# A change to a kernel

A Trainium2 kernel in Tile. Each change is traced through the code before it is run; then its result is given, and at the end why.

## The inputs

From the reference program:

~~~python
D_MODEL = 1024
BATCH = 1
SEQ = 1024
DEPTH = 1
GM_WIDTH = D_MODEL
GM_GROUPS = 8
GM_GROUP_DIM = GM_WIDTH // GM_GROUPS
GM_CHUNK = 128
SSM_D_INNER = 2 * D_MODEL
SSM_HEAD_DIM = 64
SSM_HEADS = SSM_D_INNER // SSM_HEAD_DIM
SSM_GROUPS = 8
SSM_HEADS_PER_GROUP = SSM_HEADS // SSM_GROUPS
SSM_STATE = 128
SSM_CONV = 4
SSM_CHUNK = 128
SSM_CONV_DIM = SSM_D_INNER + 2 * SSM_GROUPS * SSM_STATE
N_BRANCH = 2
SPLITS = (
    GM_WIDTH,
    2 * GM_WIDTH,
    3 * GM_WIDTH,
    3 * GM_WIDTH + SSM_D_INNER,
    3 * GM_WIDTH + SSM_D_INNER + SSM_CONV_DIM,
    3 * GM_WIDTH + SSM_D_INNER + SSM_CONV_DIM + SSM_HEADS,
    3 * GM_WIDTH + SSM_D_INNER + SSM_CONV_DIM + SSM_HEADS + D_MODEL,
)
N_IN = 3 * GM_WIDTH + SSM_D_INNER + SSM_CONV_DIM + SSM_HEADS + N_BRANCH * D_MODEL
EPS = 1e-6
kernel_name = "hybrid_gmlp_ssd_gated_merge"
_drawn_inputs = setup_inputs
def setup_inputs(seed: int = 0) -> dict:
    key = jax.random.key(seed)
    ks = jax.random.split(key, 24)
    nrm = jax.random.normal
    L, D = DEPTH, D_MODEL
    dt0 = jnp.exp(jax.random.uniform(ks[10], (L, SSM_HEADS), minval=np.log(1e-3), maxval=np.log(1e-1)))
    return {
        "x": nrm(ks[0], (BATCH, SEQ, D), jnp.float32),
        "c": nrm(ks[1], (BATCH, D), jnp.float32),
        "ada_w": nrm(ks[2], (L, D, 3 * D), jnp.float32) * D ** -0.5,
        "ada_b": 0.01 * nrm(ks[3], (L, 3 * D), jnp.float32),
        "norm_w": 1.0 + 0.1 * nrm(ks[4], (L, D), jnp.float32),
        "w_in": nrm(ks[5], (L, D, N_IN), jnp.float32) * D ** -0.5,
        "gm_ln_w": 1.0 + 0.1 * nrm(ks[6], (L, GM_WIDTH), jnp.float32),
        "gm_ln_b": 0.01 * nrm(ks[7], (L, GM_WIDTH), jnp.float32),
        "gm_ws": nrm(ks[8], (L, GM_GROUPS, GM_CHUNK, GM_CHUNK), jnp.float32) * GM_CHUNK ** -0.5,
        "gm_bs": 1.0 + 0.1 * nrm(ks[9], (L, GM_GROUPS, GM_CHUNK), jnp.float32),
        "conv_w": nrm(ks[11], (L, SSM_CONV, SSM_CONV_DIM), jnp.float32) * SSM_CONV ** -0.5,
        "conv_b": 0.01 * nrm(ks[12], (L, SSM_CONV_DIM), jnp.float32),
        "dt_bias": dt0 + jnp.log(-jnp.expm1(-dt0)),
        "a_log": jnp.log(jax.random.uniform(ks[13], (L, SSM_HEADS), minval=1.0, maxval=16.0)),
        "d_skip": 1.0 + 0.1 * nrm(ks[14], (L, SSM_HEADS), jnp.float32),
        "ssm_norm_w": 1.0 + 0.1 * nrm(ks[15], (L, SSM_D_INNER), jnp.float32),
        "w_proj_a": nrm(ks[16], (L, GM_WIDTH, D), jnp.float32) * GM_WIDTH ** -0.5,
        "w_proj_b": nrm(ks[17], (L, SSM_D_INNER, D), jnp.float32) * SSM_D_INNER ** -0.5,
        "w_out": nrm(ks[18], (L, D, D), jnp.float32) * D ** -0.5,
        "final_norm_w": 1.0 + 0.1 * nrm(ks[19], (D,), jnp.float32),
    }
def setup_inputs(seed=0):
    import zlib
    import numpy as np
    out = dict(_drawn_inputs(seed))
    spreads = {}
    factors = {'ada_b': 5.493,
     'gm_ln_w': 3.422,
     'gm_ln_b': 39.527,
     'conv_b': 24.003,
     'd_skip': 20.294,
     'gm_bs': 2.72}
    for name, (base, spread) in spreads.items():
        noise = np.random.default_rng([zlib.crc32(name.encode()), seed]).standard_normal(out[name].shape)
        drawn = base * np.exp(spread * noise) if base else spread * noise
        out[name] = __import__('jax').numpy.asarray(drawn.astype(out[name].dtype))
    for name, factor in factors.items():
        out[name] = (out[name] * factor).astype(out[name].dtype)
    return out
~~~

## The kernel

This version passes the check below. Parts that the changes do not touch are left out, as marked.

~~~python
from contextlib import ExitStack
import concourse.bass as bass
import concourse.tile as tile
from concourse import mybir
from concourse._compat import with_exitstack
from concourse.masks import make_identity
F32 = mybir.dt.float32
F32R = mybir.dt.float32r
I32 = mybir.dt.int32
AF = mybir.ActivationFunctionType
ALU = mybir.AluOpType
PSUM = bass.MemoryType.PSUM
DRAM = bass.MemoryType.DRAM
P = 128
D = 1024
S = 1024
KT = D // P
NCH = S // P
NG = 8
HPG = 4
NH = 32
HD = 64
# ... lines 23 to 27 left out
COL_GA, COL_GB = 9248, 10272
@with_exitstack
def hybrid_kernel(
    ctx: ExitStack,
    tc: tile.TileContext,
    x, c, ada_w, ada_b, norm_w, w_in, gm_ln_w, gm_ln_b, gm_ws, gm_bs, conv_w, conv_b,
    dt_bias, a_log, d_skip, ssm_norm_w, w_proj_a, w_proj_b, w_out, final_norm_w,
# ... lines 35 to 41 stand in the diff
    w_proj_a, w_proj_b, w_out = w_proj_a[0], w_proj_b[0], w_out[0]
    dram = ctx.enter_context(tc.tile_pool(name="dram", bufs=1, space=DRAM))
    def dt_(shape, name):
        return dram.tile(shape, F32, name=name, tag=name)
    acs_d = dt_([NG, 4, HPG, 256], "acs_d")
    rs_d = [dt_([1, S], f"rs_d{g}") for g in range(NG)]
    v_d = dt_([NG, P, NCH * P], "v_d")
    ya_d = [dt_([P, S], f"ya_d{g}") for g in range(NG)]
    mt_d = [dt_([P, S], f"mt_d{g}") for g in range(NG)]
    yb_d = [dt_([P, S], f"yb_d{n}") for n in range(2 * NG)]
    wo_d = [dt_([P, D], f"wo_d{k}") for k in range(KT)]
    th_d = dt_([2 * D, S], "th_d")
    dt_d = dt_([2 * NH, S], "dt_d")
    wb_d = [dram.tile([P, 5, 2, 512], F32, name=f"wb_d{k}", tag=f"wb_d{k}") for k in range(KT)]
    s_d = [dt_([P, 4, 6, 256], f"s_d{g}") for g in range(NG)]
    const = ctx.enter_context(tc.tile_pool(name="const", bufs=1))
    def cst(shape, name, dt=F32):
        return const.tile(shape, dt, name=name, tag=name)
    pin = tc.keep_in_program_order
    def mm(acc, l, r, first=True, last=True):
        pin(PE.matmul(acc, l, r, start=first, stop=last))
    def tp(dst, src, idn):
        pin(PE.transpose(dst, src, idn))
    def f32(t):
        return t.bitcast(F32)
# ... lines 67 to 73 stand in the diff
    G.memset(ones, 1.0)
    tri = cst([P, P], "tri")
    G.affine_select(out=tri, in_=ones, compare_op=ALU.is_ge, fill=0.0, base=0,
                    pattern=[[1, P]], channel_multiplier=-1)
    nhalf = cst([P, NCH], "nhalf")
    V.memset(nhalf, -0.5)
    def rsqrt(dst, v, tmp):
        V.tensor_scalar(dst.bitcast(I32), v.bitcast(I32), -0.5, float(0x5F3759DF),
                        op0=ALU.mult, op1=ALU.add)
        for _ in range(3):
            V.tensor_mul(tmp, dst, dst)
            V.scalar_tensor_tensor(tmp, tmp, -0.5, v, op0=ALU.mult, op1=ALU.mult)
            V.scalar_tensor_tensor(dst, tmp, 1.5, dst, op0=ALU.add, op1=ALU.mult)
# ... lines 87 to 91 left out
    dskt = cst([P, 16], "dskt")
    dsk = cst([P, NH], "dsk")
    sc = cst([P, KT], "sc")
    dthq = cst([P, NCH * NH], "dthq")
    dde = cst([P, NCH * NH], "dde")
    nacs = cst([P, NCH * NH], "nacs")
    cd = cst([P, NCH * NH], "cd")
    ssq = cst([P, NG * NCH], "ssq")
# ... lines 100 to 104 left out
    hpool = tc.tile_pool(name="hpool", bufs=1, reuse_waits="tile")
    hp = hpool.__enter__()
    BN = ("b11", "t1", "t2", "b22", "t3", "b21", "t4")
    bop = {}
    for nm in BN:
        bop[nm] = [[hp.tile([P, 512], F32R, name=f"{nm}{v}{k}", tag=f"{nm}{v}{k}") for k in range(4)] for v in "hl"]
    KS = (0, 4, 1, 5, 2, 6, 3, 7)
    W0 = 288
    NB0 = 3
    ps0 = tc.tile_pool(name="ps0", bufs=1, space=PSUM)
    psum0 = ps0.__enter__()
# ... lines 116 to 118 left out
    def last_split(nm):
        hi, lo, t = bop[nm][0][3], bop[nm][1][3], hfs[{"t1": (3, 0), "t2": (7, 1), "t3": (3, 1), "t4": (7, 0)}[nm]]
        pin(A.copy(hi, t))
        pin(V.tensor_sub(lo, t, f32(hi)))
    w4pool = tc.tile_pool(name="w4pool", bufs=1, side="right", reuse_waits="tile")
    w4p = w4pool.__enter__()
# ... lines 125 to 127 left out
    with tc.tile_pool(name="p0", bufs=1, reuse_waits="tile") as p0:
        pxs = {(0, 0): ax("px0_0", "px")}
# ... lines 130 to 132 left out
        xt = [p0.tile([P, D], F32, name=f"x{t}", tag=f"x{t}") for t in range(NCH)]
# ... lines 134 to 150 left out
        at = 0
        for src, n in [(c, 8), (norm_w, 8), (ada_b, 24)]:
# ... lines 153 to 161 left out
        def load_w0(n):
            k = KS[n]
            raw = p0.tile([P, W0], F32, name=f"w0r{n}", tag="w0r", bufs=2)
# ... lines 165 to 168 left out
        def split_w0(n):
            raw, wd, hi, lo = wk[n]
# ... lines 171 to 183 left out
        at = 0
        for src, n in [(conv_b, 32), (ssm_norm_w, 16), (gm_ln_w, 8), (gm_ln_b, 8)]:
# ... lines 186 to 199 left out
        def matvec(n):
# ... lines 201 to 205 left out
            row = p0.tile([P, 256], F32, name=f"row{n}", tag="row", bufs=2)
            pin(V.tensor_copy(row, pm[:, 0:256]) if n == 0 else A.copy(row, pm[:, 0:256]))
            mds[n] = row
        def modulation(n):
            k, pm, row = KS[n], pms[n], mds[n]
# ... lines 211 to 217 left out
        def transposes(n, h):
            k = KS[n]
            px = pxs[n, h] if n + h == 0 else ax(f"px{n}_{h}", "px")
# ... lines 221 to 223 left out
        def rows_of_h(n, h):
            k, md, px = KS[n], mds[n], pxs[n, h]
# ... lines 226 to 271 left out
        def first_products(n):
            raw, wd, wh, wl = wk[n]
# ... lines 274 to 333 left out
        def small_parameters():
# ... lines 335 to 339 left out
            for hh in range(2):
                part = slice(hh * HD, (hh + 1) * HD)
                pin(V.tensor_copy(dskt[part, :], dsk.rearrange("p (i h) -> p i h", h=2)[part, :, hh]))
# ... lines 343 to 349 left out
        for n in range(KT):
            todo = prepare(n + 1) if n + 1 < KT else {}
            for at, _ in enumerate(first_products(n), 1):
                if at == 1 and n + 2 < KT:
                    load_aw(n + 2)
                    load_w0(n + 2)
                if at == 1 and n == 1:
                    load(dtb, dt_bias.to_broadcast([P, NH]))
                    load(abc, a_log.to_broadcast([P, NH]))
                    load(dsk, d_skip.to_broadcast([P, NH]))
# ... lines 360 to 363 left out
                if at == 2 and 0 < n < KT - 1:
# ... lines 365 to 367 left out
    wpool = tc.tile_pool(name="wpool", bufs=1, reuse_waits="tile")
    wp = wpool.__enter__()
    wspool = tc.tile_pool(name="wspool", bufs=1, reuse_waits="tile")
    wsp = wspool.__enter__()
    gmpool = tc.tile_pool(name="gmpool", bufs=1, side="right", reuse_waits="tile")
    gm = gmpool.__enter__()
    gxpool = tc.tile_pool(name="gxpool", bufs=1, side="right", reuse_waits="tile")
    gx = gxpool.__enter__()
    def first_gate(i):
        sg = wide(f"sg{i}")
        for h in range(2):
            A.activation(sg[:, h * 512 : (h + 1) * 512], accs[i][h], AF.Tanh, scale=0.5)
        later(1 + i, store, th_d[(i - 1) * P : i * P, :], sg)
    def first_dt():
        dtt = wide("dtt")[0 : 2 * NH, :]
        for h in range(2):
            pin(V.tensor_copy(dtt[:, h * 512 : (h + 1) * 512], accs[0][h][0 : 2 * NH, :]))
        later(2, store, dt_d, dtt)
    def bank(name):
        if pairs_done:
            pairs_done.append(name)
            if len(pairs_done) % 4 == 2:
                return psum.tile([P, 512], F32, name=name, tag="px", bufs=2)
        return psum.tile([P, 512], F32, name=name, tag="bk", bufs=6)
    tasks = []
    slot = [0]
    def later(delay, f, *a):
        tasks.append((slot[0] + delay, f, a))
    def run_tasks():
        slot[0] += 1
        due = [t for t in tasks if t[0] <= slot[0]]
        for t in due:
            tasks.remove(t)
            t[1](*t[2])
    def wt(name, tag, bufs, dt=F32R):
        return (wsp if tag == "ws" else wp).tile([P, 512], dt, name=name, tag=tag, bufs=bufs)
    def pair_weights(name, c1, c2, pinned=False, parts_later=False):
        a = {}
        for nm, col, k0 in (("11", c1, 0), ("21", c2, 0), ("22", c2, 4), ("12", c1, 4)):
# ... lines 407 to 409 left out
        s1, s2, s4 = (wt(f"s{i}{name}", "ws", 8, F32) for i in (1, 2, 4))
        s3 = a["21"]
        parts = {"p1": a["11"], "p5": s1, "p6": s2, "p3": s4, "p2": a["12"], "p7": s3, "p4": a["22"]}
        ops = {}
        def parts_of(*nms):
            for nm in nms:
                if nm not in ops:
                    ops[nm] = wt(f"{nm}{name}h", "wh", 8), wt(f"{nm}{name}l", "wl", 8)
                (hi, lo), t, keep = ops[nm], parts[nm], pin if pinned or parts_later else lambda i: i
                keep(A.copy(hi, t))
                keep(V.tensor_sub(lo, t, f32(hi)))
        if pinned:
            for nm in parts:
                ops[nm] = wt(f"{nm}{name}h", "wh", 8), wt(f"{nm}{name}l", "wl", 8)
# ... lines 424 to 427 left out
            pin(V.tensor_sub(s2, s1, a["11"]))
# ... lines 429 to 432 left out
            def stage(n):
                if n == 0:
                    pin(V.tensor_sub(s4, a["12"], s2))
# ... lines 436 to 440 left out
                elif n == 2:
# ... lines 442 to 444 left out
                    seconds.extend(pair_weights(*todo[1][:3], parts_later=True))
# ... lines 446 to 452 left out
        else:
            V.tensor_add(s1, s3, a["22"])
            V.tensor_sub(s2, s1, a["11"])
            V.tensor_sub(s4, a["12"], s2)
            V.tensor_sub(s3, a["11"], s3)
            if parts_later:
                return ops, parts_of
            parts_of("p1", "p5", "p6", "p3", "p2", "p7", "p4")
        return ops
    def product(ps, l, bn, first=True):
        (lh, ll), (rh, rl) = l, bop[bn]
        for n, (lw, r) in enumerate(((lh, rh), (lh, rl), (ll, rh))):
            for k in range(4):
                pin(PE.matmul(ps, lw[:, k * P : (k + 1) * P], r[k], start=first and n + k == 0,
                              stop=n == 2 and k == 3, skip_group_check=not first))
        run_tasks()
    pending, pairs_done = [], []
    def pair(name, ops, done1, done2, after=None, whole=False):
        keep = pin if name in first_c1 and not p2r else lambda i: i
        after = after or (lambda n: None)
        def out(f, *a):
            with tc.high_priority():
                keep(f(*a))
        def p2():
            pz = bank(f"z{name}")
            product(pz, ops["p2"], "b21")
            out(V.tensor_add, c1[:, 0:512], c1[:, 0:512], pz)
        px = psum.tile([P, 512], F32, name=f"x{name}", tag="px", bufs=2)
        product(px, ops["p1"], "b11")
        c1 = first_c1.pop(name) if name in first_c1 else wide(f"c1{name}")
        out(A.copy, c1[:, 0:512], px)
        after(0)
        py = bank(f"y{name}")
# ... lines 486 to 488 left out
        out(A.copy, p5, py)
        after(1)
        if pending:
            pending.pop()()
        product(px, ops["p6"], "t2", False)
        out(A.copy, c1[:, 512:1024], px)
# ... lines 495 to 502 left out
        product(px, ops["p7"], "t3", False)
        c2 = c2 or wide(f"c2{name}")
        out(V.tensor_add, c2[:, 512:1024], p5, px)
# ... lines 506 to 509 left out
        def p4():
            product(px, ops["p4"], "t4", False)
            out(A.copy, c2[:, 0:512], px)
# ... lines 513 to 515 left out
        else:
            pending.append(p4)
# ... lines 518 to 520 left out
    bst = gx.tile([P, NCH, NG, 6], F32, name="bst", tag="bst")
    mv = gx.tile([P, NCH, 2], F32, name="mv", tag="mv")
    vr = gx.tile([P, 3, NCH], F32, name="vr", tag="vr")
    def dt_part1():
# ... lines 525 to 529 left out
        later(2, dt_part1a, dtt, sm1, sm2)
    def dt_part1a(dtt, sm1, sm2):
        v3 = lambda t: t.rearrange("p (a b) -> p a b", a=NCH)
        bc = lambda t: t.unsqueeze(1).to_broadcast([P, NCH, NH])
        n = NCH * NH
# ... lines 535 to 541 left out
        A.activation(e, e, AF.Exp, scale=-1.0)
# ... lines 543 to 557 left out
    def dt_part1d(e, pl, dtr, dth, adt):
        v3 = lambda t: t.rearrange("p (a b) -> p a b", a=NCH)
        bc = lambda t: t.unsqueeze(1).to_broadcast([P, NCH, NH])
        V.scalar_tensor_tensor(pl, pl, 1.0, e, op0=ALU.add, op1=ALU.mult)
        V.tensor_scalar(dtr, dtr, 0.0, 0.5, op0=ALU.max, op1=ALU.mult)
# ... lines 563 to 594 left out
        G.affine_select(out=wsn, in_=wsn, compare_op=ALU.is_ge, fill=0.0, base=0,
                        pattern=[[0, NG], [-1, P]], channel_multiplier=1)
# ... lines 597 to 665 left out
    def wb_sums(i):
        raw = wbr.pop(i)
# ... lines 668 to 704 left out
    def mix(g):
# ... lines 706 to 708 left out
        for q in range(2):
# ... lines 710 to 713 left out
            V.scalar_tensor_tensor(
                ya[:, q * 512 : (q + 1) * 512].rearrange("p (a b) -> p a b", a=4),
                pm.rearrange("p (a b) -> p a b", a=4), lnw[:, g : g + 1],
                bsb[:, gs].unsqueeze(1).to_broadcast([P, 4, P]), op0=ALU.mult, op1=ALU.add)
# ... lines 718 to 723 left out
    def u_done(g):
        def done(cu):
            A.activation(cu, cu, AF.Gelu_apprx_tanh)
            V.tensor_mul(cu, cu, vns[g])
            store(ya_d[g], cu)
        return done
    def conv_done(i, g, r):
        def done(cc):
            ac = wide(f"ac{i}")
            A.activation(ac, cc, AF.Identity, scale=conv_wt[:, 3, i : i + 1], bias=conv_bt[:, i : i + 1])
            for s in (1, 2, 3):
                V.scalar_tensor_tensor(ac[:, s:], cc[:, : S - s], conv_wt[:, 3 - s, i : i + 1], ac[:, s:],
                                       op0=ALU.mult, op1=ALU.add)
            A.activation(ac, ac, AF.Silu)
            store(s_d[g][:, :, r, :], ac.rearrange("p (s t) -> p s t", s=4))
        return done
    def z_done(g, j):
        def done(cz):
            A.activation(cz, cz, AF.Silu)
            store(s_d[g][:, :, 4 + j, :], cz.rearrange("p (s t) -> p s t", s=4))
        return done
    def gate_done(i):
        def done(cg):
            A.activation(cg, cg, AF.Tanh, scale=0.5)
            store(th_d[i * P : (i + 1) * P, :], cg)
# ... lines 749 to 752 left out
    for g in range(0, NG, 2):
        jobs.append((f"v{g}", COL_V + g * P, COL_V + (g + 1) * P, v_done(g), v_done(g + 1), None))
    convs = []
    for g in range(NG):
        convs.append((f"cb{g}", COL_XBC + (24 + g) * P, COL_XBC + (16 + g) * P,
                      conv_done(24 + g, g, 0), conv_done(16 + g, g, 1), None))
        convs.append((f"x{g}", COL_XBC + 2 * g * P, COL_XBC + (2 * g + 1) * P,
                      conv_done(2 * g, g, 2), conv_done(2 * g + 1, g, 3), None))
    light = []
    for g in range(NG):
        light.append((f"z{g}", COL_Z + 2 * g * P, COL_Z + (2 * g + 1) * P, z_done(g, 0), z_done(g, 1), None))
    gpairs = []
    for i in range(2, 16, 2):
        gpairs.append((f"g{i}", gcol(i), gcol(i + 1), gate_done(i), gate_done(i + 1), None))
    for g in range(NG):
        jobs.append(convs.pop(0))
        jobs.append((f"uz{g}", COL_ZG + g * P, COL_U + g * P, zg_done(g), u_done(g), g))
    light = [p for q in zip(light, gpairs[:5] + [None] * 3) for p in q if p]
    while convs:
        jobs.append(convs.pop(0))
        for _ in range(1 if len(convs) in (1, 4, 7) else 2):
            jobs.append(light.pop(0))
    tail = gpairs[5:]
    def fac(t, g, s):
        return t.rearrange("p (c h) -> p c h", h=NH)[:, 2 * s : 2 * s + 2, HPG * g : HPG * (g + 1)]
    NSET = 5
# ... lines 779 to 785 stand in the diff
            nstep[0] += 1
            pool, b = (p2r, 2) if n < 2 else (p2q, NSET - 2)
            dcy = pool.tile([P, HPG, 2, P], F32, name=f"dcy{nm}", tag="dcy", bufs=b)
            load(dcy.rearrange("p h i l -> p (h i l)"),
                 acs_d[g, s].rearrange("h t -> (h t)").unsqueeze(0).to_broadcast([P, HPG * 256]))
            sl = pool.tile([P, 6, 256], F32, name=f"sl{nm}", tag="sl", bufs=b)
            load(sl, s_d[g][:, s])
            if n < 2:
                ea = p2r.tile([P, 2, 256], F32, name=f"ea{nm}", tag="ea", bufs=2)
            else:
# ... lines 796 to 802 stand in the diff
                             dcy.rearrange("p (j e) i l -> p e j (i l)", e=2)[hh * HD : (hh + 1) * HD, hh], AF.Exp)
# ... lines 804 to 814 stand in the diff
            for i in range(2):
                tsl = slice(i * P, (i + 1) * P)
                mm(pc[:, i * P : (i + 1) * P], sl[:, 1, tsl], sl[:, 0, tsl])
# ... lines 818 to 839 stand in the diff
                    j, hh = h // 2, h % 2
# ... lines 841 to 897 stand in the diff
        def squares(self, yz, sq, keep=lambda i: i):
            for j in range(2):
                keep(A.activation(sq[j], yz[:, j], AF.Square))
            keep(G.tensor_add(sq[0], sq[0], sq[1]))
        def post2(self, q, sq):
            g = self.g
# ... lines 904 to 909 stand in the diff
                c8 = slice(g * NCH, (g + 1) * NCH)
# ... lines 911 to 923 stand in the diff
    done_f, done_d = [0], [0]
    def fetch(n):
        while done_f[0] < min(n, len(order)):
            g, s = order[done_f[0]]
            groups[g].fetch(s)
            done_f[0] += 1
    def decays(n):
        while done_d[0] < min(n, len(order)):
            g, s = order[done_d[0]]
            groups[g].decay(s)
            done_d[0] += 1
    def start_ssd():
        fetch(2)
        for n in range(2):
            later(3 + 5 * n, decays, n + 1)
            g, s = order[n]
            later(13 + n, groups[g].prep, s)
# ... lines 941 to 943 left out
    later(216, dt_part1)
    later(9, mix_weights)
    for i in range(4):
        later(145 + 14 * i, gate_part, [2 * i, 2 * i + 1])
    yas, was, war, ya_raw, ya_tags = [], {}, {}, {}, {}
    room = [f"{nm}{v}{k}" for nm in BN for v in "hl" for k in range(4)]
    def take(name, tag=None, dt=F32R):
        return hp.tile([P, 512], dt, name=name, tag=tag or room.pop(0))
    def ring(n):
        return [room.pop(0) for _ in range(n)], [0]
    def turn(r, name, dt=F32R):
        tags, at = r
        at[0] += 1
        return take(name, tags[(at[0] - 1) % len(tags)], dt)
    def ya_load(k):
        ya_tags[k] = tags = [room.pop(0) for _ in range(4)]
        yh, yl = ([take(f"y{v}{k}{i}", tags[2 * n + i]) for i in range(2)] for n, v in enumerate("hl"))
# ... lines 961 to 963 left out
    def ya_operand(k):
        yh, yl = ya_raw[k]
        for i in range(2):
            pin(A.copy(yh[i], f32(yl[i])))
            pin(V.tensor_sub(yl[i], f32(yl[i]), f32(yh[i])))
        yas.append((yh, yl))
    war_r, wah_r, wal_r = [], [], []
    def wa_load(dd):
        war[dd] = []
        for i in range(2):
            wr = turn(war_r[0], f"wa{dd}_{i}", F32)
            load(wr.rearrange("p (k c) -> p k c", k=4),
# ... lines 976 to 987 stand in the diff
            ya_load(1)
        elif n == 1:
            for r, c in ((war_r, 2), (wah_r, 2), (wal_r, 2)):
                r.append(ring(c))
            wa_load(0)
            more = [room.pop(0) for _ in range(2)]
            room.extend(more)
# ... lines 995 to 997 left out
        if n == 4:
            for k in range(2):
                ya_operand(k)
            wa_block(0)
# ... lines 1002 to 1004 left out
    held, seconds, fold = [], [], []
    NPRE = 20
    pre = None
    ops = pair_weights(*todo[0][:3], pinned=True)
    ps0.__exit__(None, None, None)
    ps1 = tc.tile_pool(name="ps1", bufs=1, space=PSUM, reuse_waits="tile")
    psum = ps1.__enter__()
    p2r = None
    for n, (name, _, _, d1, d2, g) in enumerate(todo):
        if n == 4:
            later(5, stats)
        if n == NPRE:
            gxpool.__exit__(None, None, None)
            prepool = tc.tile_pool(name="prepool", bufs=1, side="right", reuse_waits="tile")
            pre = prepool.__enter__()
            fold.append(pre.tile([P, NH], F32, name="fold", tag="fold"))
            wb_load(0)
            for i in range(len(quarters)):
                later(2 + 43 * i // 10, wb_quarter, i)
        if n == len(jobs):
            while tasks:
                run_tasks()
            prepool.__exit__(None, None, None)
            gmpool.__exit__(None, None, None)
            w4pool.__exit__(None, None, None)
            p2rpool = tc.tile_pool(name="p2r", bufs=1, side="right", reuse_waits="tile")
            p2r = p2rpool.__enter__()
            w4[:] = [p2r, 4]
            first_c1[name] = wide(f"c1{name}")
        if 0 < n < len(todo) - 1:
            nxt = pair_weights(*todo[n + 1][:3])
        if n + 2 == len(todo):
            wspool.__exit__(None, None, None)
            p2xpool = tc.tile_pool(name="p2x", bufs=1, side="right", reuse_waits="tile")
            p2x = p2xpool.__enter__()
            start_ssd()
        if g is not None:
            later(1 if g else 3, mix, g)
            if g + 1 < NG:
                later(7, mix_load, g + 1)
        if n + 1 == len(todo):
            pair(name, ops, lambda t: held.append((d1, t)), lambda t: held.append((d2, t)), beside, True)
        else:
            pair(name, ops, d1, d2, ops.get("after"), n in (3, len(jobs) - 1))
        ops = nxt if n else seconds[0]
    wpool.__exit__(None, None, None)
    p2qpool = tc.tile_pool(name="p2q", bufs=1, side="right", reuse_waits="tile")
    p2q = p2qpool.__enter__()
    def proj_a():
        for dd in range(KT):
            if dd + 2 < KT:
                wa_load(dd + 2)
            ths, pms = [], []
            for h in range(2):
                th = turn(tha_r, f"tha{dd}_{h}", F32)
                load(th, th_d[dd * P : (dd + 1) * P, h * 512 : (h + 1) * 512])
                ths.append(th)
                pms.append(bank(f"pma{dd}_{h}"))
            for k in range(KT):
                wh, wl = was[dd][k // 4]
                yh, yl = yas[k]
                ks = slice(k % 4 * P, (k % 4 + 1) * P)
                for n, (lw, r) in enumerate(((wh, yh), (wh, yl), (wl, yh))):
                    for h in range(2):
# ... lines 1069 to 1084 stand in the diff
    while tasks:
        run_tasks()
    pairs_done.append("")
    for k in (6, 7):
        ya_operand(k)
    decays(3)
    for f, t in held:
        f(t)
    decays(4)
    fill = proj_a()
    left = [3 * KT * KT]
    def draw(n):
        for _ in range(n):
            left[0] -= next(fill, 1) is None
    def item(f, s):
        with tc.high_priority():
            f(s)
        run_tasks()
# ... lines 1103 to 1125 stand in the diff
        return [psb.tile([P, 512], F32, name=f"{name}{j}", tag=f"b{c}{j}") for j in range(4)]
    big_r = [0]
    def big(name, dt=F32):
        pool, tag, b = ((p2r, "dcy", 2), (p2q, "dcy", 3), (p2q, "dcy", 3), (p2q, "dcy", 3), (p2r, "w4", 4),
                        (p2r, "w4", 4), (p2r, "dcy", 2), (p2r, "w4", 4), (p2r, "w4", 4))[big_r[0] % 9]
        big_r[0] += 1
        return pool.tile([P, S], dt, name=name, tag=tag, bufs=b)
    tags_of = {}
    def slot_tile(name, dt=F32):
        tag = room.pop(0)
        t = hp.tile([P, 512], dt, name=name, tag=tag)
        tags_of[name] = tag
        return t
    def give(name):
        room.append(tags_of.pop(name))
    n_gate = [0]
    def gate_slot(name):
        n_gate[0] += 1
        pool, tag, b = ((p2x, "xd", 3), (p2x, "xe", 3), (p2r, "ea", 2), (p2x, "xd", 3), (p2x, "xe", 3), (p2x, "xd", 3),
                        (p2x, "xe", 3), (p2r, "ea", 2))[n_gate[0] % 8]
        return pool.tile([P, 512], F32, name=name, tag=tag, bufs=b)
    first, rest = room[:3], room[10:21]
    del room[10:21], room[:3]
    rb_r, bh_r, bl_r = (([first[n]] + [rest.pop(0) for _ in range(c)], [0]) for n, c in enumerate((3, 4, 4)))
    yt, rbs = {}, {}
    def y_load(n, h):
        hs = slice(h * 512, (h + 1) * 512)
        if n % 2 == 0:
            rbs[n // 2, h] = rb = turn(rb_r, f"rb{n}_{h}", F32)
            load(rb, rs_d[n // 2][:, hs].to_broadcast([P, 512]))
        yt[n, h] = t = slot_tile(f"yn{n}_{h}")
        load(t, yb_d[n][:, hs])
    def y_norm(n, h):
        t = yt[n, h]
        V.scalar_tensor_tensor(t, t, snw[:, n : n + 1], rbs[n // 2, h], op0=ALU.mult, op1=ALU.mult)
    units = [(nm, k) for nm in ("p1", "p2", "p5", "p3", "p6", "p7", "p4") for k in range(KT)]
    aops, bops, raws = {}, {}, {}
    fresh = {"p1": (0, 0), "p2": (KT, 0), "p5": (0, 1), "p3": (KT, 1)}
    def loads(u):
        nm, k = units[u]
        if nm in fresh:
# ... lines 1167 to 1169 left out
        if nm in WB:
            load(f32(t), wb_d[k][:, WB[nm]])
        else:
            raws[u] = raw = gate_slot(f"{nm}r{k}")
            n = k if nm == "p1" else KT + k
            load(raw, w_proj_b[n * P : (n + 1) * P, 0:512])
    def operands(u):
        nm, k = units[u]
        if nm in fresh:
# ... lines 1179 to 1181 left out
        b21, b22 = yt.get((KT + k, 0)), yt.get((KT + k, 1))
# ... lines 1183 to 1185 left out
        elif nm == "p6":
            V.tensor_sub(b12, b22, b12)
            give(f"yn{KT + k}_1")
# ... lines 1189 to 1191 left out
        keep = pin if u < 4 else lambda i: i
        keep(A.copy(hi, t))
        keep(V.tensor_sub(lo, t, f32(hi)))
        bops[u] = hi, lo
        if nm not in WB:
            a, raw = aops[u], raws.pop(u)
            keep(A.copy(a[:, 0], raw))
            keep(V.tensor_sub(a[:, 1], raw, f32(a[:, 0])))
        if nm == "p6":
            V.tensor_sub(b21, b21, b12)
        elif nm == "p7":
            give(f"yn{k}_0")
            give(f"yn{k}_1")
        elif nm == "p4":
            give(f"yn{KT + k}_0")
    def multiply(u, ps):
        nm, k = units[u]
        first = nm in ("p1", "p2", "p5")
        a, (bh, bl) = aops.pop(u), bops.pop(u)
        for j in range(4):
            js = slice(j * P, (j + 1) * P)
            for n, (v, r) in enumerate(((0, bh), (0, bl), (1, bh))):
                pin(PE.matmul(ps[j], a[:, v, js], r, start=first and n + k == 0, stop=n == 2 and k == KT - 1,
                              skip_group_check=not first))
    gates = {}
    def gate_load(b, h):
        hs = slice(h * 512, (h + 1) * 512)
        th, ma = gate_slot(f"tg{b}_{h}"), gate_slot(f"ma{b}_{h}")
        load(th, th_d[(KT + b) * P : (KT + b + 1) * P, hs])
        load(ma, mt_d[b][:, hs])
# ... lines 1222 to 1224 left out
    def m_slot(name):
        if m_sl:
            if not places:
                pool, b = m_sl.pop(0)
                t = pool.tile([P, 3, 512], F32R, name=f"m{name}", tag="sl", bufs=b)
                places.extend(t[:, i] for i in range(3))
            return places.pop(0)
        return places.pop(0) if places else slot_tile(name, F32R)
    m_sl = [(p2r, 2), (p2q, 3), (p2q, 3), (p2q, 3), (p2r, 2)]
    GATES = {"p5": (0, 0), "p6": (0, 1), "p7": (4, 1), "p4": (4, 0)}
    def merged(b, h, c, name):
        th, ma = gates.pop((b, h))
        V.scalar_tensor_tensor(th, th, 1.0, c, op0=ALU.add, op1=ALU.mult)
        V.tensor_add(th, th, ma)
        hi, lo = m_slot(f"mh{b}_{h}"), m_slot(f"ml{b}_{h}")
        if name:
            give(name)
        A.copy(hi, th)
# ... lines 1243 to 1248 left out
        if u + LEAD < len(units):
            operands(u + LEAD)
    for u in range(LOAD):
        loads(u)
        if u > 1:
            operands(u - 2)
    draw(left[0] + 1)
    room.extend(tag for k in (KT - 2, KT - 1) for tag in ya_tags[k])
    for tags, _ in (war_r[0], wah_r[0], wal_r[0], tha_r, y1_r, ym_r):
        room.extend(tags)
    ps1.__exit__(None, None, None)
    ps3 = tc.tile_pool(name="ps3", bufs=1, space=PSUM, reuse_waits="tile")
    psb = ps3.__enter__()
    wo, wor = {}, {}
    KO = (4, 5, 6, 7, 0, 1, 2, 3)
    def wo_load(k):
        wor[k] = [[slot_tile(f"wo{v}{k}_{c}", F32R) for v in "hl"] for c in range(2)]
        for c in range(2):
            load(f32(wor[k][c][1]), wo_d[k][:, c * 512 : (c + 1) * 512])
    def wo_parts(k):
        for hi, lo in wor[k]:
            A.copy(hi, f32(lo))
            V.tensor_sub(lo, f32(lo), f32(hi))
        wo[k] = wor.pop(k)
    psx = psy = None
    sums, more = [], []
    for u, (nm, k) in enumerate(units):
        if k == 0:
            if nm == "p1":
                psy = banks("yp2", "y")
                psx = banks("x", "x")
                rows_bank[0] = lambda name: psy[int(name[2:]) - 6]
            elif nm == "p5":
                psy = banks(f"y{nm}", "y")
            elif nm == "p6":
                room.extend(rb_r[0])
            ps = psy if nm in ("p2", "p5", "p3") else psx
# ... lines 1286 to 1292 stand in the diff
            n = k // 2 + (4 if nm == "p4" else 0)
            kept = 2 * (16 - len(mhl)) - len(places) - 3 * len(m_sl)
            if len(room) >= 4 + kept and len(wor) + len(wo) < KT:
                wo_load(KO[len(wor) + len(wo)])
        if nm == "p4" and k % 2 and wor:
            wo_parts(next(iter(wor)))
        if k % 2 and more and nm not in ("p2", "p5"):
            merged(*more.pop(0))
        if k == KT - 1:
            for j in range(4):
                with tc.high_priority():
                    if nm == "p1":
                        t = slot_tile(f"c11_{j}")
                        A.copy(t, psx[j])
                        more.append((j, 0, t, f"c11_{j}"))
                    elif nm == "p2":
                        V.tensor_add(more[j][2], more[j][2], psy[j])
                    elif nm in ("p5", "p3"):
                        t = slot_tile(f"{nm}_{j}")
                        A.copy(t, psy[j])
                        sums.append(t)
                    elif nm == "p6":
                        V.tensor_add(sums[4 + j], sums[4 + j], psx[j])
                        more.append((j, 1, sums[4 + j], f"p3_{j}"))
                    elif nm == "p7":
                        V.tensor_add(sums[j], sums[j], psx[j])
                        more.append((4 + j, 1, sums[j], f"p5_{j}"))
                    elif nm == "p4":
                        merged(4 + j, 0, psx[j], None)
    room.extend(bh_r[0] + bl_r[0])
# ... lines 1323 to 1327 left out
    ps3.__exit__(None, None, None)
    ps4 = ctx.enter_context(tc.tile_pool(name="ps4", bufs=1, space=PSUM, reuse_waits="tile"))
# ... lines 1330 to 1333 left out
    def inv_root(sq):
        y, t, v = sq[:, 2:3], sq[:, 3:4], sq[:, 1:2]
        V.tensor_scalar(t, sq[:, 0:1], 1.0 / D, EPS, op0=ALU.mult, op1=ALU.add)
        V.tensor_scalar(y.bitcast(I32), t.bitcast(I32), -0.5, float(0x5F3759DF), op0=ALU.mult, op1=ALU.add)
        V.tensor_scalar_mul(v, t, -0.5)
        for _ in range(3):
            V.scalar_tensor_tensor(t, y, y, v, op0=ALU.mult, op1=ALU.mult)
            V.scalar_tensor_tensor(y, t, 1.5, y, op0=ALU.add, op1=ALU.mult)
        return y
    def out_product(ps, t, k, c, cs):
        tsl = slice(t % 4 * P, (t % 4 + 1) * P)
        for a, b in ((0, 0), (0, 1), (1, 0)):
            mm(ps, mhl[k, t // 4][a][:, tsl], wo[k][c][b][:, cs], k == KO[0] and a + b == 0, k == KO[-1] and a == 1)
    xrs = {}
    def ask_x(t):
        xrs[t] = p2q.tile([P, S], F32, name=f"xr{t}", tag="dcy", bufs=3)
        load(xrs[t], x[t * P : (t + 1) * P, :])
    tiles = [4, 5, 6, 7, 0, 1, 2, 3]
# ... lines 1352 to 1360 left out
    for n, t in enumerate(tiles):
# ... lines 1362 to 1365 left out
        r = p2r.tile([P, S], F32, name=f"r{t}", tag="dcy", bufs=2)
        sq = dthq[:, 4 * n : 4 * n + 4]
        last = n == NCH - 1
# ... lines 1369 to 1403 left out
def kernel(**inputs):
# ... lines 1405 to 1411 left out
    for name in _INS:
        a = _np.ascontiguousarray(inputs[name])
        arrays[f"in_{name}_dram"] = a
        args.append(nc.dram_tensor(f"in_{name}_dram", a.shape, _mybir.dt.from_np(a.dtype), kind="ExternalInput").ap())
    for i, (shape, dtype) in enumerate(_OUTS):
        dt = _mybir.dt.from_np(_np.dtype(dtype))
        args.append(nc.dram_tensor(f"out_{i}_dram", shape, dt, kind="ExternalOutput").ap())
# ... lines 1419 to 1423 left out
~~~

## The check

Each version is built for the chip and then run in the instruction-level simulator with its race detector on. The run must end, and the outputs must be finite and agree with the reference within bounds. A version can fail by a data race, a semaphore race, a deadlock, NaN or inf, wrong values, a read of memory that it has not written, or a refusal by the build. The simulator fills memory that was never written with NaN and refuses most reads of bytes that still belong to an earlier tile. Tile gives a tile its slot at its first write; tiles of one tag take their slots in the order in which the code first writes them, while other ready work may be reordered; a deadlock over slots is found when the kernel is built.

## Change 1, to the kernel above

~~~diff
--- before.py
+++ after.py
@@ -35,7 +35,16 @@
     out,
 ):
     nc = tc.nc
-    V, A, G, PE = nc.vector, nc.scalar, nc.gpsimd, nc.tensor
+    hand = [False]
+    class Engine:
+        def __init__(self, e):
+            self.e = e
+        def __getattr__(self, name):
+            f = getattr(self.e, name)
+            if not hand[0]:
+                return f
+            return lambda *a, **k: tc.keep_in_program_order(f(*a, **k))
+    V, A, G, PE = Engine(nc.vector), Engine(nc.scalar), Engine(nc.gpsimd), nc.tensor
     ctx.enter_context(nc.allow_non_contiguous_dma(reason="small parameter vectors"))
     x, out = x[0], out[0]
     ada_w, w_in, gm_ws, gm_bs = ada_w[0], w_in[0], gm_ws[0], gm_bs[0]
@@ -67,7 +76,7 @@
     def load(dst, src):
         pin(nc.sync.dma_start(dst, src))
     def store(dst, src):
-        nc.scalar.dma_start(dst, src)
+        A.dma_start(dst, src)
     ident = cst([P, P], "ident")
     make_identity(nc, ident)
     ones = cst([P, P], "ones")
@@ -779,7 +788,8 @@
     nstep, nst = [0], [0]
     class Group:
         def __init__(self, g):
-            self.g, self.pre, self.st, self.yz, self.y = g, {}, None, {}, {}
+            self.g, self.pre, self.st, self.nxt, self.yz, self.y = g, {}, None, None, {}, {}
+            self.raw, self.xs, self.bn = {}, {}, {}
         def fetch(self, s):
             g, nm = self.g, f"{self.g}_{s}"
             n = nstep[0] % NSET
@@ -796,7 +806,9 @@
                 ea = turn(ea_r, f"ea{nm}", F32).rearrange("p (j t) -> p j t", j=2)
             self.pre[s] = (sl, dcy, ea)
         def decay(self, s):
-            g = self.g
+            self.decay_rows(s)
+            self.decay_exps(s)
+        def decay_rows(self, s):
             sl, dcy, ea = self.pre[s]
             for hh in range(2):
                 A.activation(ea[hh * HD : (hh + 1) * HD],
@@ -804,11 +816,17 @@
             d8 = dcy.rearrange("p h i l -> p (h i) l")
             G.affine_select(out=d8, in_=d8, compare_op=ALU.is_ge, fill=-1e30, base=0,
                             pattern=[[0, 2 * HPG], [1, P]], channel_multiplier=-1)
-            sub = fac(nacs, g, s)
+        def decay_exps(self, s):
+            dcy = self.pre[s][1]
+            sub = fac(nacs, self.g, s)
             for i in range(2):
                 for h in range(HPG):
                     A.activation(dcy[:, h, i, :], dcy[:, h, i, :], AF.Exp, bias=sub[:, i, h : h + 1])
         def prep(self, s):
+            self.prep_products(s)
+            self.prep_b(s)
+            self.prep_xe(s)
+        def prep_products(self, s):
             g, nm = self.g, f"{self.g}_{s}"
             sl, dcy, ea = self.pre[s]
             px, pc = bank(f"px{nm}"), bank(f"pc{nm}")
@@ -818,22 +836,35 @@
                 tp(pc[:, 256 + i * P : 256 + (i + 1) * P], sl[:, 1, tsl], ident)
                 tp(px[:, i * 256 : i * 256 + P], sl[:, 2, tsl], ident)
                 tp(px[:, i * 256 + P : i * 256 + 256], sl[:, 3, tsl], ident)
-            x4 = px.rearrange("p (i h w) -> p i h w", i=2, h=HPG)
-            xs = []
-            for v, f in (("xd", dthq), ("xe", dde)):
-                t = p2x.tile([P, 512], F32, name=f"{v}{nm}", tag=v, bufs=3)
-                V.tensor_tensor(t.rearrange("p (i h w) -> p i h w", i=2, h=HPG), x4,
-                                fac(f, g, s).unsqueeze(3).to_broadcast([P, 2, HPG, HD]), op=ALU.mult)
-                xs.append(t)
             d3 = dcy.rearrange("p h i l -> p h (i l)")
             V.tensor_tensor(d3, d3, pc[:, 0:256].unsqueeze(1).to_broadcast([P, HPG, 256]), op=ALU.mult)
-            bn = p2x.tile([P, 256], F32, name=f"bn{nm}", tag="bn", bufs=3)
-            A.copy(bn, pc[:, 256:512])
-            self.pre[s] = (sl, dcy, bn, xs[0], xs[1], ea)
+            self.raw[s] = px, pc
+            self.xs[s] = [self.weighted(s, "xd", dthq)]
+        def weighted(self, s, v, f):
+            t = p2x.tile([P, 512], F32, name=f"{v}{self.g}_{s}", tag=v, bufs=3)
+            four = lambda t: t.rearrange("p (i h w) -> p i h w", i=2, h=HPG)
+            V.tensor_tensor(four(t), four(self.raw[s][0]),
+                            fac(f, self.g, s).unsqueeze(3).to_broadcast([P, 2, HPG, HD]), op=ALU.mult)
+            return t
+        def prep_b(self, s):
+            self.bn[s] = bn = p2x.tile([P, 256], F32, name=f"bn{self.g}_{s}", tag="bn", bufs=3)
+            A.copy(bn, self.raw[s][1][:, 256:512])
+        def prep_xe(self, s):
+            self.xs[s].append(self.weighted(s, "xe", dde))
+        def state(self, name):
+            k = nst[0] % 5
+            nst[0] += 1
+            if k < 2:
+                return st_home[:, k * 256 : (k + 1) * 256]
+            pool, b = ((p2x, 1), (p2q, 2), (p2q, 2))[k - 2]
+            return pool.tile([P, 256], F32, name=name, tag="st", bufs=b)
+        def decayed(self, dst, s, i):
+            v3 = lambda t: t.rearrange("p (h w) -> p h w", h=HPG)
+            G.tensor_mul(v3(dst), v3(self.st), fac(cd, self.g, s)[:, i].unsqueeze(2).to_broadcast([P, HPG, HD]))
         def front(self, s):
             g, nm = self.g, f"{self.g}_{s}"
-            sl, dcy, bn, xd, xe, ea = self.pre[s]
-            v3 = lambda t: t.rearrange("p (h w) -> p h w", h=HPG)
+            sl, dcy, ea = self.pre[s]
+            bn, (xd, xe) = self.bn[s], self.xs[s]
             yi = bank(f"yi{nm}")
             for i in range(2):
                 for h in range(HPG):
@@ -841,57 +872,62 @@
                     mm(yi[hh * HD : (hh + 1) * HD, j * 256 + i * P : j * 256 + (i + 1) * P],
                        xd[:, i * 256 + h * HD : i * 256 + (h + 1) * HD], dcy[:, h, i, :])
             sp = bank(f"sp{nm}")
-            self.y[s] = yi
+            last = s == NCH // 2 - 1
+            for i in range(1 if last else 2):
+                mm(sp[:, i * 256 : (i + 1) * 256], bn[:, i * P : (i + 1) * P], xe[:, i * 256 : (i + 1) * 256])
+            self.y[s] = y1 = turn(y1_r, f"y1{nm}", F32).rearrange("p (j t) -> p j t", j=2)
+            for j in range(2):
+                V.scalar_tensor_tensor(y1[:, j], sl[:, 2 + j], dskt[:, 2 * g + j : 2 * g + j + 1],
+                                       yi[:, j * 256 : (j + 1) * 256], op0=ALU.mult, op1=ALU.add)
             self.sts = [self.st]
-            for i in range(2 if s < NCH // 2 - 1 else 1):
-                mm(sp[:, i * 256 : (i + 1) * 256], bn[:, i * P : (i + 1) * P], xe[:, i * 256 : (i + 1) * 256])
-            for i in range(2 if s < NCH // 2 - 1 else 1):
-                pool, tag, b = st_r[nst[0] % 4 if nst[0] % 4 < 3 else 2]
-                nst[0] += 1
-                s2 = pool.tile([P, 512 if pool is hp else 256], F32, name=f"st{nm}_{i}", tag=tag, bufs=b)[:, 0:256]
-                if self.st is None:
-                    V.tensor_copy(s2, sp[:, 0:256])
-                else:
-                    G.tensor_mul(v3(s2), v3(self.st),
-                                 fac(cd, g, s)[:, i].unsqueeze(2).to_broadcast([P, HPG, HD]))
-                    V.tensor_add(s2, s2, sp[:, i * 256 : (i + 1) * 256])
-                self.st = s2
-                self.sts.append(s2)
+            if self.st is None:
+                self.st = self.state(f"st{nm}_0")
+                V.tensor_copy(self.st, sp[:, 0:256])
+            else:
+                self.st = self.nxt
+                V.tensor_add(self.st, self.st, sp[:, 0:256])
+            self.sts.append(self.st)
+            self.nxt = None
+            if not last:
+                self.nxt = self.state(f"st{nm}_1"), sp
+                self.decayed(self.nxt[0], s, 1)
         def back(self, s):
-            sl = self.pre[s][0]
-            yn = bank(f"yn{self.g}_{s}")
+            g, nm = self.g, f"{self.g}_{s}"
+            sl, dcy, ea = self.pre[s]
+            yn = bank(f"yn{nm}")
             for i in range(2):
                 if self.sts[i] is not None:
                     for j in range(2):
                         mm(yn[:, j * 256 + i * P : j * 256 + (i + 1) * P], self.sts[i][:, j * P : (j + 1) * P],
                            sl[:, 0, i * P : (i + 1) * P])
-            self.evacuate(s, self.y.pop(s), yn)
-            if s % 2:
-                self.post(s // 2)
-        def evacuate(self, s, yi, yn):
-            g, nm = self.g, f"{self.g}_{s}"
-            sl, ea = self.pre[s][0], self.pre[s][5]
             if s % 2 == 0:
                 self.yz[s // 2] = p2r.tile([P, 2, 512], F32, name=f"yz{nm}", tag="w4", bufs=4)
             yz = self.yz[s // 2][:, :, (s % 2) * 256 : (s % 2 + 1) * 256]
-            y1 = turn(y1_r, f"y1{nm}", F32).rearrange("p (j t) -> p j t", j=2)
-            for j in range(2):
-                V.scalar_tensor_tensor(y1[:, j], sl[:, 2 + j], dskt[:, 2 * g + j : 2 * g + j + 1],
-                                       yi[:, j * 256 : (j + 1) * 256], op0=ALU.mult, op1=ALU.add)
+            y1 = self.y.pop(s)
             m = turn(ym_r, f"ym{nm}", F32).rearrange("p (j t) -> p j t", j=2)
             t0 = 0 if s else P
             V.tensor_tensor(m[:, :, t0:], yn.rearrange("p (j l) -> p j l", j=2)[:, :, t0:], ea[:, :, t0:], op=ALU.mult)
             G.tensor_add(y1[:, :, t0:], y1[:, :, t0:], m[:, :, t0:])
+            if self.nxt is not None:
+                self.st, sp = self.nxt
+                V.tensor_add(self.st, self.st, sp[:, 256:512])
+                self.nxt = self.state(f"st{nm}_2")
+                self.decayed(self.nxt, s + 1, 0)
             G.tensor_mul(yz, y1, sl[:, 4:6])
+            if s % 2:
+                self.post(s // 2)
         def post(self, q):
             g = self.g
-            for j in range(2):
-                store(yb_d[2 * g + j][:, q * 512 : (q + 1) * 512], self.yz[q][:, j])
             yz = self.yz[q]
+            def leave():
+                for j in range(2):
+                    store(yb_d[2 * g + j][:, q * 512 : (q + 1) * 512], yz[:, j])
             if g < NG - 2 or q == 0:
-                later(5, self.squares, yz, [yz[:, j] for j in range(2)])
+                later(3, leave)
+                later(9, self.squares, yz, [yz[:, j] for j in range(2)])
                 later(17, self.post2, q, yz[:, 0])
             else:
+                later(1, leave)
                 sq = [turn(r, f"sq{g}", F32) for r in (y1_r, ym_r)]
                 later(1, self.squares, yz, sq, pin)
                 later(9, self.post2, q, sq[0])
@@ -904,6 +940,9 @@
             pq = bank(f"pq{g}_{q}")
             for i in range(4):
                 mm(pq[:, i : i + 1], sq[:, i * P : (i + 1) * P], ones[:, 0:1])
+            later(1, self.post2b, q, pq)
+        def post2b(self, q, pq):
+            g = self.g
             V.tensor_scalar(ssq[:, g * NCH + q * 4 : g * NCH + q * 4 + 4], pq[:, 0:4], 1.0 / 256, EPS,
                             op0=ALU.mult, op1=ALU.add)
             if q == 1:
@@ -911,13 +950,17 @@
                 G.tensor_tensor(ssq[:, c8], ssq[:, c8], nhalf, op=ALU.pow)
                 if g < NG - 2:
                     later(8, self.post3)
-        def post3(self):
+        def post3(self, at_once=False):
             g = self.g
             pr = rows_bank[0](f"pr{g}")
             tp(pr[0:NCH, 0:P], ssq[:, g * NCH : (g + 1) * NCH], ident)
             row = (cwt, tri)[g % 2][0:NCH, :]
             V.tensor_copy(row, pr[0:NCH, 0:P])
-            store(rs_d[g].rearrange("o (c p) -> (o c) p", p=P), row)
+            to = rs_d[g].rearrange("o (c p) -> (o c) p", p=P)
+            if at_once:
+                store(to, row)
+            else:
+                later(1, store, to, row)
     groups = [Group(g) for g in range(NG)]
     rows_bank = [bank]
     order = [(2 * r + j, s) for r in range(NG // 2) for s in range(4) for j in range(2)]
@@ -976,12 +1019,17 @@
                  w_proj_a[i * 512 : (i + 1) * 512, dd * P : (dd + 1) * P].rearrange("(k p) c -> p k c", p=P))
             war[dd].append(wr)
     def wa_block(dd):
+        wa_high(dd)
+        wa_low(dd)
+    def wa_high(dd):
         was[dd] = []
-        for i, wr in enumerate(war.pop(dd)):
+        for i, wr in enumerate(war[dd]):
             wh, wl = turn(wah_r[0], f"wah{dd}_{i}"), turn(wal_r[0], f"wal{dd}_{i}")
             A.copy(wh, wr)
+            was[dd].append((wh, wl))
+    def wa_low(dd):
+        for (wh, wl), wr in zip(was[dd], war.pop(dd)):
             V.tensor_sub(wl, wr, f32(wh))
-            was[dd].append((wh, wl))
     def beside(n):
         if n == 0:
             ya_load(0)
@@ -1069,16 +1117,23 @@
                         mm(pms[h], lw[:, ks], r[h], k + n == 0, k == KT - 1 and n == 2)
                     yield
                 if k == 1 and dd + 1 < KT:
-                    wa_block(dd + 1)
+                    wa_high(dd + 1)
+                if k == 3 and dd + 1 < KT:
+                    wa_low(dd + 1)
             keep = pin if dd == KT - 1 else lambda i: i
             for h in range(2):
                 keep(V.scalar_tensor_tensor(ths[h], ths[h], 1.0, pms[h], op0=ALU.add, op1=ALU.mult))
             for h in range(2):
-                keep(nc.scalar.dma_start(mt_d[dd][:, h * 512 : (h + 1) * 512], ths[h]))
+                to = mt_d[dd][:, h * 512 : (h + 1) * 512]
+                if hand[0]:
+                    later(1, store, to, ths[h])
+                else:
+                    keep(A.dma_start(to, ths[h]))
     for r in (war_r, wah_r, wal_r):
         r[0][0].extend(room.pop(0) for _ in range(2))
     tha_r, ea_r, y1_r, ym_r = (ring(c) for c in (4, 3, 2, 2))
-    st_r = [(hp, room.pop(0), 1), (p2x, "st", 1), (p2q, "st", 2)]
+    st_tag = room.pop(0)
+    st_home = take("st_home", st_tag, F32)
     fetch(4)
     wa_load(1)
     fetch(5)
@@ -1103,23 +1158,37 @@
     def step(n, *fs):
         for f in fs:
             item(getattr(groups[order[n][0]], f), order[n][1])
+    N = len(order)
+    def of(n, f):
+        g, s = order[n]
+        getattr(groups[g], f)(s)
+    hand[0] = True
     draw(6)
     for n in range(2):
         step(n, "front")
         draw(10)
-    for n in range(len(order)):
+    for n in range(N):
+        ahead3 = 0 < n < N - 3
+        if ahead3:
+            of(n + 3, "decay_rows")
         if n > 1:
             step(n, "front")
             draw(10 if n == 2 else 4 + n % 2)
+        if 0 < n < N - 1:
+            of(n + 1, "prep_xe")
         step(n, "back")
-        if n + 2 < len(order):
-            step(n + 2, "prep")
+        if n + 2 < N:
+            step(n + 2, "prep_products")
+        if ahead3:
+            of(n + 3, "decay_exps")
+        if n + 2 < N:
+            of(n + 2, "prep_b")
         fetch(n + 6)
-        decays(n + 4)
     while tasks:
         draw(2)
         run_tasks()
-    room.extend(ea_r[0] + [st_r[0][1]])
+    hand[0] = False
+    room.extend(ea_r[0] + [st_tag])
     room.extend(tag for k in range(KT - 2) for tag in ya_tags[k])
     draw(left[0] - 5)
     def banks(name, c):
@@ -1286,7 +1355,7 @@
         multiply(u, ps)
         ahead(u)
         if nm == "p1" and k in (4, 5):
-            groups[NG - 6 + k].post3()
+            groups[NG - 6 + k].post3(True)
         if k % 2 and nm in GATES:
             gate_load(GATES[nm][0] + k // 2, GATES[nm][1])
         if nm in ("p7", "p4") and k % 2 == 0:
~~~

### Trace

1. The hunks, in order.
 - `Engine` wraps V, A and G. While `hand[0]` is true, every result is passed to `keep_in_program_order`. PE stays bare, and `store` now goes through `A`.
 - `Group` gains `nxt`, `raw`, `xs` and `bn`. `decay` is split into `decay_rows` and `decay_exps`. `prep` is split into `prep_products`, `prep_b` and `prep_xe`, with tags "xd", "xe" and "bn" at bufs=3.
 - `state` is a rotation of five places: two halves of `st_home`, one p2x "st" and two p2q "st".
 - `front` takes y1 early and starts the next state's decay. `back` finishes that state and starts another decay.
 - `post`, `post2` and `post3` have delayed stores and a split `post2b`.
 - `wa_block` is split in two. `proj_a` delays its store.
 - `st_r` becomes `st_tag` with `st_home`. The main loop is reordered under `hand`. The late `post3` calls pass `True`.

2. The wrapper. Does any V/A/G call return something that cannot be pinned? The calls under `hand` are compute instructions and `A.dma_start`, and the passing code already pins both kinds (`pin(A.copy(...))`, `keep(nc.scalar.dma_start(...))`). Direct attributes such as `tensor_add` come back as bound methods. Closed.

3. Decay and prep coverage. `decays(4)` does steps 0 to 3. `ahead3` holds for n=1..28 and covers steps 4 to 31, each with rows before exps. `fetch(5)` precedes the loop and n=0 runs `fetch(6)`, so step 4's tiles exist at n=1. `fetch(n + 6)` reuses step n's set after `back(n)`. Start-up preps 0 and 1 in full. n=0 runs `prep_products` and `prep_b` for step 2, and n=1 runs `prep_xe` for step 2 before `front(2)`. At n=30, xe is made for step 31. Every `front` finds `bn` and two entries in `xs`.

4. In `prep_products`, px is read for xd now and for xe one trip later. Its bank is a pool tile whose last reader is that second multiply, so the slot stays held until then. `dcy` gets its exps first: step n+2's `decay_exps` ran one trip earlier (step 4: exps at n=1, products at n=2). Closed.

5. The y1 ring has 2 tags. `front(0)` and `front(1)` take both before any `back`. `front(2)` comes after `back(0)`, which pops and last reads y1(0). At most two y1 tiles are live, and a third y1's first write waits only on earlier readers.

6. State arithmetic. The old loop gave `s2 = st * cd(s,i) + sp_i`. In the new code `front(s)` with a prior state adds sp[0:256] to a tile that `back(s-1)` pre-decayed with `cd` of `(s, 0)`. It then decays with `(s, 1)`, and `back` adds sp[256:512]. At s=0, `st` is None and chunk 0 is copied. At s=3, `last` leaves `nxt` None. `self.nxt` is a tuple only between `front` and `back`, and `back` unpacks it before storing a plain tile. The formulas match.

7. State storage. Are five rotating places enough? `nst` starts at 0. Name group 0's states A1, A2, ... and group 1's B1, B2, ...
 - front(0): A1 in k=0 (`st_home` columns 0-255), A2 in k=1 (`st_home` columns 256-511).
 - front(1): B1 in k=2 (p2x), B2 in k=3 (p2q).
 - back(0): `self.st` becomes A2, A3 in k=4.
 - back(1): `self.st` becomes B2, B3 in k=0. A1's readers (A2's decay and back(0)'s matmul) are all earlier in the code.
 - front(2), which is (group 0, s=1): `self.sts = [self.st]` records A2. Then `self.st = self.nxt` is A3, appended. Now `self.nxt = self.state(...)` is call number 6, and 6 % 5 = 1, so A4 is `st_home[:, 256:512]`.

8. Is A2 still needed after that? `self.decayed(self.nxt[0], s, 1)` inside front(2) writes A3 times `cd` over those 256 columns. The next item of trip n=2, `step(n, "back")`, issues `mm(yn..., self.sts[i][:, j * P : ...], sl[:, 0, ...])` with `sts[0]` = A2, the same columns. The read stands later in the code than the overwrite.

9. Could dependency tracking rescue it? For a pool tile allocated anew, the slot is withheld until the old tile's last reader. `st_home` is one tile taken once by `take("st_home", st_tag, F32)`, and A2 and A4 are slices of it. Tracking then orders the matmul after the preceding write, so it faithfully delivers A4's bytes. That gives no race and no stale-tile refusal: the bytes are finite and belong to the current tile.

10. The corresponding case for group 1: front(3) makes B4 as call 8, k=3, while B2 (call 3, k=3) is needed by back(3). Both are p2q tiles with bufs=2, so B4's decay on GpSimd waits for back(3)'s yn matmul. That matmul needs B2, B3 (whose add precedes B4's decay on Vector) and a bank. It does not read B4, and the task for squares is nine slots off, so no cycle appears here.

11. A middle trip. front(2) makes A4 = call 6, back(2) A5 = 7, front(3) B4 = 8, back(3) B5 = 9, front(4) A6 = 10. `sts[0]` is then A4, a distance of 4, so it is safe. At the next pair, calls start at 14. n=8 makes A1 = 14, A2 = 15, A3 = 16, and n=9 makes 17, 18 and 19. front(10) makes A4 = 20. 20 - 15 = 5, and both fall in k=0, `st_home` again. The overwrite therefore recurs for group 2.

12. Size of the error. Group 0's chunk 2 gets C times the decayed state after chunk 2, instead of the state after chunk 1. That product times `ea` goes into y1, then yz, `yb_d` and the squares for the row scale, for 128 positions of 256 channels, and group 2 likewise. The D skip is scaled by 20.294 and dilutes it, but the carried state is a sum over 256 positions and slow heads retain it. The comparison bound is not printed.

13. Remaining places. `post` binds `yz` before the delayed `leave`. At +3 it reads yz before `squares` at +9 overwrites it; in the last groups at q = 1 `squares` writes to separate sq tiles. `post2b` reads pq one slot later, still the same tile. `wa_high` reads `war[dd]` and `wa_low` pops it, at k=1 and k=3, before `was[dd + 1]` is used in the next dd. `post3(True)` stores directly, since no task loop follows. `room.extend(ea_r[0] + [st_tag])` returns the tag after the last state use.

14. Weighing. Step 8's overwrite follows from program order and holds on every schedule. It builds, is ordered, and stays finite. No earlier deadlock or unwritten read was found in the printed lines. The forecast is finite wrong values, with some doubt only because the tolerance is unseen.

Verdict before the run: it gives wrong values (chance of passing: 10 in 100).

### Result

The version deadlocked.

~~~text
DeadlockException: Deadlock detected!
Tile sp2_0_9357 (needed by I-9358, InstMatmult from kernel.py::71) is waiting for a slot of tag 'px' of pool 'ps1' (bufs=2); all of that tag's slots are held by pma2_1_9141, px3_0_9310.
Tile sl3_2_9421 (needed by I-9422, InstDMACopy from kernel.py::77) is waiting for a slot of tag 'sl' of pool 'p2q' (bufs=3); all of that tag's slots are held by sl2_0_9021, sl2_2_9340, sl3_0_9095.
If the tiles on a line above must be live at the same time, raise bufs= for their tag or give some of them another tag.
  line 1488, in kernel: with _tile.TileContext(nc, schedule_with_timeline_sim=True) as tc:
~~~

## Trying a fix

`sp2_0` needs a "px" bank, and `px3_0` and `pma2_1` hold both. Every fourth bank has that tag: after `px3_0` come `pc3_0`, `pq0_0` (17 slots after step 2's `back`), `yi2_0`, `sp2_0`. `pma2_1` waits for draw 73; step 8 reaches 63. `px3_0` is freed by `prep_xe` of step 9, which the change put after `front` of step 8 and pinned behind its Vector work, which needs `sp2_0`. `sl3_2` waits behind step 8's `back`, the last user of `sl2_0`. Running `prep_xe` before `front` frees the bank and keeps the split. Trace step 8's fault remains behind this: state indices 1 and 6 share half of `st_home` while `back` still needs the first. Five places suffice when each is returned after `back`'s products, so a free list replaces the rotation.

~~~diff
--- before.py
+++ after.py
@@ -853,10 +853,5 @@
             self.xs[s].append(self.weighted(s, "xe", dde))
         def state(self, name):
-            k = nst[0] % 5
-            nst[0] += 1
-            if k < 2:
-                return st_home[:, k * 256 : (k + 1) * 256]
-            pool, b = ((p2x, 1), (p2q, 2), (p2q, 2))[k - 2]
-            return pool.tile([P, 256], F32, name=name, tag="st", bufs=b)
+            return st_free.pop(0)
         def decayed(self, dst, s, i):
             v3 = lambda t: t.rearrange("p (h w) -> p h w", h=HPG)
@@ -909,4 +904,5 @@
             V.tensor_tensor(m[:, :, t0:], yn.rearrange("p (j l) -> p j l", j=2)[:, :, t0:], ea[:, :, t0:], op=ALU.mult)
             G.tensor_add(y1[:, :, t0:], y1[:, :, t0:], m[:, :, t0:])
+            st_free.extend(t for t in self.sts if t is not None)
             if self.nxt is not None:
                 self.st, sp = self.nxt
@@ -1135,4 +1131,7 @@
     st_tag = room.pop(0)
     st_home = take("st_home", st_tag, F32)
+    st_free = [st_home[:, 0:256], st_home[:, 256:512]]
+    for n, (pool, b) in enumerate(((p2x, 1), (p2q, 2), (p2q, 2))):
+        st_free.append(pool.tile([P, 256], F32, name=f"st_home{n}", tag="st", bufs=b))
     fetch(4)
     wa_load(1)
@@ -1172,9 +1171,9 @@
         if ahead3:
             of(n + 3, "decay_rows")
+        if 0 < n < N - 1:
+            of(n + 1, "prep_xe")
         if n > 1:
             step(n, "front")
             draw(10 if n == 2 else 4 + n % 2)
-        if 0 < n < N - 1:
-            of(n + 1, "prep_xe")
         step(n, "back")
         if n + 2 < N:
~~~

Each `px` bank now has its last read before the next `front` asks for banks, so at most `pc`, `pq` and `pr` fall between and a long-held `pma` leaves one "px" slot usable. The "xe" ring holds two of three. States peak at five, three of the running group and two of its partner, so the list never runs dry and nothing needed is overwritten; space is unchanged. The remaining risk is another cycle in the pinned order further on. Chance of passing: 66 in 100.

The patched version passed the check.

The build finished and the check passed, so the cycle is gone; the version was not run on a chip. The patch cures it by pinning the xe multiply before `front`'s Vector work, so the change's placing of that multiply after `front` is given up. The free list answers step 8's overwrite by the code, but no run tested either hunk alone. `nst` and `state`'s `name` are now unused.

## Why change 1 failed

A first write waits for a free slot of its tag, and where every instruction on an engine is pinned, as here under `hand`, they keep program order on that engine; the message and the code give both. Matmuls were already pinned, so the long-lived accumulator could not finish first. Before the change, `prep` read px for xd and xe together, ahead of the next `front`.

For states kept in slices of one tile, a fixed rotation is safe only if a place's last reader stands in the code before its next turn. A pool tile allocated anew waits for its slot instead. A free list that takes a place back after its last reader keeps the slices safe.

On a chip. The build stops while the instructions are being ordered, so no program exists and nothing reaches a chip.

The trace in hindsight. Step 4 saw the changed lifetime, "the slot stays held until then", and closed it without asking what the reader was pinned behind or which tag the bank call drew. `len(pairs_done) % 4 == 2`, the 24 yields per `dd` and the three items per trip were printed. Step 14's "No earlier deadlock" rests on that gap, and its "It builds" is false.

Step 10 names a wait that is not there, though its finding of no cycle does not depend on it: when B4 is first written, A3's p2q slot has had its last reader in back(2), so B4 need not wait for B2.

The recount of steps 7, 8 and 11 stands: calls 1 and 6 both give `st_home[:, 256:512]`, and 15 and 20 both give its first half. The patched version no longer rotates, so its pass does not show whether that overwrite would have failed the check, as step 14 forecast, or how large its error is.

To carry over. When a change delays a pool tile's last reader past other pinned work, count the allocations of its tag up to the point where all slots are held, long-lived tiles included. Then ask whether each holder's release is pinned behind the tile that waits.
